# A change to a kernel

A Trainium2 kernel in raw Bass. Each change is traced through the code before it is run; then its result is given, and at the end why.

## The inputs

From the reference program:

~~~python
D_MODEL = 1024
BATCH = 1
SEQ = 512
DEPTH = 1
POOL_WIDTH = D_MODEL // 2
POOL_WINDOWS = (2, 4, 8, 16)
N_POOL_GROUPS = len(POOL_WINDOWS)
POOL_GROUP = POOL_WIDTH // N_POOL_GROUPS
N_HEADS = 8
HEAD_DIM = 64
ATTN_WIDTH = N_HEADS * HEAD_DIM
MOBA_BLOCK = 256
MOBA_TOPK = 3
Q_CHUNK = 32
D_FF = 4 * D_MODEL
N_BRANCHES = 2
IN_WIDTH = POOL_WIDTH + 3 * ATTN_WIDTH + N_BRANCHES * D_MODEL
EPS = 1e-6
NEG = -1e30
CHUNK = 64
D_CONV = D_MODEL
CONV_WIDTH = 31
SSM_EXPAND = 2
D_INNER = SSM_EXPAND * D_MODEL
N_SSM_HEADS = D_INNER // HEAD_DIM
D_STATE = 128
N_GROUPS = 4
SSM_CONV_WIDTH = 4
D_XBC = D_INNER + 2 * N_GROUPS * D_STATE
D_FF_2 = ((8 * D_MODEL // 3 + 255) // 256) * 256
IN_COLS = 2 * D_CONV + D_INNER + D_XBC + N_SSM_HEADS + 2 * D_MODEL
NORM_EPS = 1e-6
LN_EPS = 1e-5
_drawn_inputs = setup_inputs
def setup_inputs(seed=0):
    out = dict(first_inputs(seed))
    for name, value in second_inputs(seed + 1).items():
        if name != "x":
            out[name + "_2"] = value
    return out
def setup_inputs(seed=0):
    import zlib
    import numpy as np
    out = dict(_drawn_inputs(seed))
    spreads = {}
    factors = {'norm_mix_pre': 2.92,
     'b_gate': 8.0,
     'pool_scale': 3.743,
     'norm_mix_post': 3.606,
     'norm_mlp_pre': 4.129,
     'norm_mlp_post': 12.375,
     'b_ada_mix_2': 8.0,
     'norm_mix_w_2': 3.515,
     'conv_dw_b_2': 42.42,
     'conv_ln_w_2': 24.13,
     'conv_ln_b_2': 200.0,
     'ssm_conv_b_2': 59.146,
     'd_skip_2': 200.0,
     'ssm_norm_w_2': 18.254,
     'b_ada_ffn_2': 24.077,
     'norm_ffn_w_2': 8.0}
    for name, (base, spread) in spreads.items():
        noise = np.random.default_rng([zlib.crc32(name.encode()), seed]).standard_normal(out[name].shape)
        drawn = base * np.exp(spread * noise) if base else spread * noise
        out[name] = __import__('jax').numpy.asarray(drawn.astype(out[name].dtype))
    for name, factor in factors.items():
        out[name] = (out[name] * factor).astype(out[name].dtype)
    return out
~~~

## The kernel

This version passes the check below. Parts that the changes do not touch are left out, as marked.

~~~python
from contextlib import ExitStack
import numpy as np
import concourse.bass as bass
from concourse import mybir
F32 = mybir.dt.float32
F32R = mybir.dt.float32r
ACT = mybir.ActivationFunctionType
ALU = mybir.AluOpType
AX = mybir.AxisListType
P = 128
S = 512
D = 1024
KC = D // P
# ... lines 14 to 16 left out
QT = S // P
PANEL = 16 * P
MASKED = 1e33
LOW_PIECES = 4
# ... lines 21 to 23 left out
CONV_TAPS = 31
# ... lines 25 to 36 left out
P_WOUT = P_BRANCH + 4
P_MLP = P_WOUT + 4
# ... lines 39 to 50 left out
T_WOUT = T_BRANCH + 16
T_MLP = T_WOUT + 8
# ... lines 53 to 59 left out
T_FFN = T_WOUT2 + 8
# ... lines 61 to 77 left out
def build(nc, x_in, w_in, cols_in, poolw_in, ada_in, c_in, out):
# ... lines 79 to 84 left out
    with ExitStack() as ctx:
# ... lines 86 to 89 left out
        gemm_bank = [ctx.enter_context(nc.psum_tensor(f"gemm_bank{b}", [P, S], F32)) for b in range(4)]
        aux = [ctx.enter_context(nc.psum_tensor(f"aux_bank{b}", [P, S], F32)) for b in range(4)]
        raw = [sb(f"w_raw{s}", [P, PANEL]) for s in range(2)]
        whi = [sb(f"w_hi{s}", [P, PANEL], F32R) for s in range(2)]
        wlo = [sb(f"w_lo{s}", [P, PANEL], F32R) for s in range(2)]
        h = sb("h", [P, KC, S])
        a_hi = sb("a_hi", [P, KC, S], F32R)
        a_raw = sb("a_raw", [P, KC, S])
        a_lo = nc.alloc_sbuf_tensor_at("a_lo", [P, KC, S], F32R, offset=nc.sbuf_base - KC * S * 4)
        CHUNK = S * 4
        b_at = nc.sbuf_base
        scratch = sb("scratch", [P, 16, S])
        b_hi = nc.alloc_sbuf_tensor_at("b_hi", [P, KC, S], F32R, offset=b_at)
        b_lo = nc.alloc_sbuf_tensor_at("b_lo", [P, KC, S], F32R, offset=b_at + KC * CHUNK)
        b_raw = scratch[:, KC:2 * KC, :]
        arena_at = nc.sbuf_base
        arena = sb("arena", [P, 32, S])
# ... lines 107 to 139 left out
        sq_acc = acc31[:, 0, :]
# ... lines 141 to 157 left out
        shift_row = arena[0:2, 28, 0:2 * P]
# ... lines 159 to 180 left out
        y_sq = [sq[:, 0, :], sq[:, 1, :], tmp[:, 0, :], tmp[:, 1, :]]
        r_row = acc31[:, 1, :]
        cross = acc31[:, 1, :]
        cross_sum = row_b[:, 1, :]
        gained_sq = [tmp[:, 0, :], tmp[:, 1, :]]
        gained_sum = acc31[:, 0, :]
# ... lines 187 to 193 stand in the diff
        ident = sb("ident", [P, P])
        ones = sb("ones", [P, P])
        eps = sb("eps", [P, 2])
        table_out = sb("table_out", [P, 8])
        slopes = sb("slopes", [P, HEADS])
        recip_count = sb("recip_count", [P, 16])
# ... lines 200 to 205 left out
        w_hi_ready = sem("w_hi_ready")
        w_lo_ready = sem("w_lo_ready")
        tile_done = sem("tile_done")
        bank_free = [sem(f"bank_free{b}") for b in range(4)]
# ... lines 210 to 220 left out
        sq_ready = sem("sq_ready")
        sum_done = sem("sum_done")
# ... lines 223 to 229 left out
        a_hi_ready = sem("a_hi_ready")
        a_lo_ready = sem("a_lo_ready")
        b_hi_ready = sem("b_hi_ready")
        b_lo_ready = sem("b_lo_ready")
# ... lines 234 to 250 left out
        relu_ready = sem("relu_ready")
# ... lines 252 to 280 left out
        sq_total = sem("sq_total")
# ... lines 282 to 347 left out
        NEW_ORDER = (0, 1, 2, 4, 6, 3, 5, 7)
# ... lines 349 to 358 left out
        def _(sp):
# ... lines 360 to 368 left out
            with sp.Fori(1, P_END // 2) as i:
                for s in range(2):
                    sp.wait_ge(w_lo_ready, 2 * i + s - 1)
                    sp.dma_start(raw[s][:, :], w_in[bass.ds(2 * i + s, 1)].rearrange("a p n -> (a p) n")) \
                        .then_inc(w_loaded[s], 16)
            if P_END % 2:
                sp.wait_ge(w_lo_ready, P_END - 2)
                sp.dma_start(raw[0][:, :], w_in[P_END - 1]).then_inc(w_loaded[0], 16)
            parts = [(0, k, k + 2) for k in (0, 2, 4, 6)] + [(1, 0, 2), (1, 2, 4), (1, 4, 6), (1, 6, 7), (1, 7, 8)]
            for n, first, end in parts:
                sp.wait_ge(out_raw, KC * n + end)
                sp.dma_start(out[:, first:end, HALF[n]], a_raw[:, first:end, HALF[n]]).then_inc(out_done, 16)
            sp.wait_ge(out_done, 16 * len(parts))
        @block.gpsimd
        def _(pool):
            pool.memset(ones[:, :], 1.0).then_inc(const_step, 1)
            pool.wait_ge(const_step, 1)
            pool.affine_select(out=ident[:, :], in_=ones[:, :], compare_op=ALU.is_equal, fill=0.0, base=0,
# ... lines 387 to 394 left out
            pool.affine_select(out=causal[:, :], in_=ones[:, :], compare_op=ALU.is_ge, fill=0.0, base=0,
                               pattern=[[1, P]], channel_multiplier=-1).then_inc(consts, 1)
            def low_parts(i, s, pieces=range(LOW_PIECES)):
                if 0 in pieces:
                    pool.wait_ge(w_loaded[s], 16 * i + 16)
                    pool.wait_ge(w_hi_ready, 2 * i + s + 1)
                for q in pieces:
                    w = slice(q * PANEL // LOW_PIECES, (q + 1) * PANEL // LOW_PIECES)
                    ins = pool.tensor_tensor(wlo[s][:, w], raw[s][:, w], whi[s][:, w].bitcast(F32), ALU.subtract)
                    if q == LOW_PIECES - 1:
                        ins.then_inc(w_lo_ready, 1)
            def panels_of(at, until):
                with pool.Fori(at, until) as i:
                    low_parts(i, 0)
                    low_parts(i, 1)
# ... lines 410 to 422 stand in the diff
                pool.tensor_tensor(h[:, k, :], h[:, k, :], step3[k % 3], ALU.add).then_inc(h_ready, 1)
            panels_of(P_DT // 2 + 1, P_CONV // 2)
            low_parts(P_CONV // 2, 0)
            for k in range(1, 4):
                pool.wait_ge(sq_ready, SQ_LN + k + 1)
                if k >= 2:
                    pool.wait_ge(ln_low_step, k - 1)
                pool.tensor_tensor(ln_sq[:, 0, :], ln_sq[:, 0, :], ln_sq[:, k, :], ALU.add).then_inc(ln_low_step, 1)
            low_parts(P_CONV // 2, 1)
            panels_of(P_CONV // 2 + 1, P_END // 2)
            if P_END % 2:
                low_parts(P_END // 2, 0)
        @block.tensor
        def _(pe):
            def high_products(bank, slot, blocks, hi, lo, ready=None, of=slice(None)):
                for n, (blk, k) in list(enumerate(blocks))[of]:
                    if ready is not None:
                        pe.wait_ge(ready[0], ready[1] + n)
                    w = slice(blk * P, blk * P + P)
                    pe.matmul(gemm_bank[bank][:, :], whi[slot][:, w], hi[:, k, :], start=(n == 0), stop=False)
                    pe.matmul(gemm_bank[bank][:, :], whi[slot][:, w], lo[:, k, :], start=False, stop=False)
            def low_products(bank, slot, blocks, hi):
                last = len(blocks) - 1
                for n, (blk, k) in enumerate(blocks):
                    mm = pe.matmul(gemm_bank[bank][:, :], wlo[slot][:, blk * P:blk * P + P], hi[:, k, :],
                                   start=False, stop=(n == last))
                mm.then_inc(tile_done, 1)
            def tile_high(i, panel, t, p_it, t_it, blocks, hi, lo, ready=None, first=False, of=slice(None)):
                if first:
                    pe.wait_ge(w_hi_ready, panel + p_it * i + 1)
                pe.wait_ge(bank_free[t % 4], t // 4 + 1 + (t_it // 4) * i)
                high_products(t % 4, panel % 2, blocks, hi, lo, ready, of)
            def tile_low(i, panel, t, p_it, blocks, hi, first=False):
                if first:
                    pe.wait_ge(w_lo_ready, panel + p_it * i + 1)
                low_products(t % 4, panel % 2, blocks, hi)
            def tile(i, panel, t, p_it, t_it, blocks, hi, lo, ready=None, first=False):
                tile_high(i, panel, t, p_it, t_it, blocks, hi, lo, ready, first)
                tile_low(i, panel, t, p_it, blocks, hi, first)
            def tile_pair(tiles, hi, lo, hi_ready, lo_ready, low_weights_first):
                for n in range(len(tiles[0][5])):
                    pe.wait_ge(hi_ready[0], hi_ready[1] + n)
                    for i, panel, t, p_it, t_it, blocks in tiles:
                        blk, k = blocks[n]
                        w = slice(blk * P, blk * P + P)
                        if n == 0:
                            pe.wait_ge(w_hi_ready, panel + p_it * i + 1)
                            pe.wait_ge(bank_free[t % 4], t // 4 + 1 + (t_it // 4) * i)
                        pe.matmul(gemm_bank[t % 4][:, :], whi[panel % 2][:, w], hi[:, k, :], start=(n == 0), stop=False)
                        if low_weights_first:
                            if n == 0:
                                pe.wait_ge(w_lo_ready, panel + p_it * i + 1)
                            pe.matmul(gemm_bank[t % 4][:, :], wlo[panel % 2][:, w], hi[:, k, :], start=False, stop=False)
                if not low_weights_first:
                    for i, panel, t, p_it, t_it, blocks in tiles:
                        pe.wait_ge(w_lo_ready, panel + p_it * i + 1)
                        for blk, k in blocks:
                            pe.matmul(gemm_bank[t % 4][:, :], wlo[panel % 2][:, blk * P:blk * P + P], hi[:, k, :],
                                      start=False, stop=False)
                last = len(tiles[0][5]) - 1
                for n in range(last + 1):
                    pe.wait_ge(lo_ready[0], lo_ready[1] + n)
                    for i, panel, t, p_it, t_it, blocks in tiles:
                        blk, k = blocks[n]
                        mm = pe.matmul(gemm_bank[t % 4][:, :], whi[panel % 2][:, blk * P:blk * P + P], lo[:, k, :],
                                       start=False, stop=(n == last))
                        if n == last:
                            mm.then_inc(tile_done, 1)
            def wide(j):
                return [(2 * k + j % 2, k) for k in range(KC)]
            def spread(n):
                pe.wait_ge(rinv_ready, n + 1)
                for j in range(QT):
                    mm = pe.matmul(aux[1][:, j * P:(j + 1) * P], rinv[:, j:j + 1].to_broadcast([P, P]), ident[:, :],
                                   start=True, stop=True)
                mm.then_inc(r_ready, 1)
# ... lines 499 to 502 left out
            def first_pair():
# ... lines 504 to 507 left out
                def highs(n):
                    if n < FIRST_PIECES - 1:
                        pe.wait_ge(w_part_ready, n + 1)
                    else:
                        pe.wait_ge(w_hi_ready, 1)
                    for k in chunks(n):
                        pe.wait_ge(a_hi_ready, k + 1)
# ... lines 515 to 517 left out
                def lows(n):
                    for k in chunks(n):
                        pe.wait_ge(a_lo_ready, k + 1)
                        for t in range(2):
                            pe.matmul(gemm_bank[t][:, :], whi[0][:, block(k, t)], a_lo[:, k, :], start=False, stop=False)
                def low_weights(n):
                    last = n == FIRST_PIECES - 1
                    if last:
                        pe.wait_ge(w_lo_ready, 1)
                    else:
                        pe.wait_ge(w_low_part, n + 1)
                    for t in range(2):
# ... lines 530 to 532 left out
                        if last:
                            mm.then_inc(tile_done, 1)
# ... lines 535 to 540 left out
            def first_sums():
# ... lines 542 to 545 left out
                mm.then_inc(sum_done, 1)
            def pair_of_heads(i, first):
# ... lines 548 to 582 left out
                def values():
                    pe.wait_ge(t_read, 9 * i + 9)
                    pe.wait_ge(b_lo_ready, i + 1)
# ... lines 586 to 646 left out
            with pe.Fori(0, 2) as i:
                tile_pair([(i, P_WOUT, T_WOUT + j, 2, 4, wide(j)) for j in range(2)], a_hi, a_lo,
                          (a_hi_ready, KC + 1), (a_lo_ready, KC + 1), True)
                for j in range(2, 4):
                    tile(i, P_WOUT + j // 2, T_WOUT + j, 2, 4, wide(j), a_hi, a_lo, first=j % 2 == 0)
# ... lines 652 to 654 left out
            def sums_of_sum(steps, squares_made=None):
# ... lines 656 to 660 left out
                for n, of in enumerate(parts):
                    for j in range(QT):
                        mm = pe.matmul(aux[0][:, j:j + 1], of[:, j * P:(j + 1) * P], ones[:, 0:1],
                                       start=(n == 0 and j == 0), stop=(n == len(parts) - 1 and j == QT - 1),
                                       skip_group_check=True)
                mm.then_inc(sum_done, 1)
            def keep_products(bank, count):
                for _ in range(count):
                    pe.matmul(aux[bank][:, :], whi[P_MLP % 2][:, 0:P], whi[P_MLP % 2][:, 0:S], start=True, stop=True)
            pe.wait_ge(w_hi_ready, P_MLP + 1)
            keep_products(1, 6)
            sums_of_sum(9)
            keep_products(1, 3)
            spread(1)
            for j in range(QT):
# ... lines 676 to 696 stand in the diff
                for j in range(2, 8):
                    tile(i, P_MLP + 4 + j // 2, T_MLP + 8 + j, 8, 16, wide(j), b_hi, b_lo, first=j % 2 == 0)
            def sums_of_parts():
                pe.wait_ge(sq_sum_step, 17)
                pe.wait_ge(gained_step, KC - 2)
                pe.wait_ge(cross_step, 2 * (KC - 2) + 1)
                for n, of in ((0, sq_sum), (1, gained_sum), (2, cross_sum)):
                    for j in range(QT):
                        mm = pe.matmul(aux[0][:, 3 * j + n:3 * j + n + 1], of[:, j * P:(j + 1) * P], ones[:, 0:1],
                                       start=(n == 0 and j == 0), stop=False, skip_group_check=True)
                mm.then_inc(early_sums, 1)
            def sums_of_last():
                pe.wait_ge(cross_step, 2 * (KC - 2) + 2)
                for j in range(QT):
                    pe.matmul(aux[0][:, 3 * j + 2:3 * j + 3], cross[:, j * P:(j + 1) * P], ones[:, 0:1],
                              start=False, stop=False, skip_group_check=True)
                pe.wait_ge(ysq_ready, 16)
                for j in range(QT):
                    mm = pe.matmul(aux[0][:, 3 * j:3 * j + 2], sq[:, 1, j * P:(j + 1) * P], one_gain2[:, :],
                                   start=False, stop=(j == QT - 1), skip_group_check=True)
                mm.then_inc(sum_done, 2)
            mlp(0, True)
            with pe.Fori(1, MLP_GROUPS) as i:
                mlp(i, False)
# ... lines 721 to 723 left out
            spread(3)
# ... lines 725 to 730 left out
            def first_three():
                three = [(P_DT, T_DT, 0), (P_GRP, T_GRP, 0), (P_GRP, T_GRP + 1, 1)]
                for k in range(KC):
                    pe.wait_ge(a_hi_ready, 3 * KC + k + 1)
                    for panel, t, j in three:
                        w = slice((2 * k + j) * P, (2 * k + j + 1) * P)
                        if k == 0:
                            pe.wait_ge(w_hi_ready, panel + 1)
                            pe.wait_ge(bank_free[t % 4], t // 4 + 1)
                        pe.matmul(gemm_bank[t % 4][:, :], whi[panel % 2][:, w], a_hi[:, k, :], start=(k == 0), stop=False)
                        if k == 0:
                            pe.wait_ge(w_lo_ready, panel + 1)
                        pe.matmul(gemm_bank[t % 4][:, :], wlo[panel % 2][:, w], a_hi[:, k, :], start=False, stop=False)
                for tiles in (three[:1], three[1:]):
                    for k in range(KC):
                        pe.wait_ge(a_lo_ready, 3 * KC + k + 1)
                        for panel, t, j in tiles:
# ... lines 748 to 750 left out
                            if k == KC - 1:
                                mm.then_inc(tile_done, 1)
# ... lines 753 to 872 left out
            def token_sums(parts, signal):
                for n, of in enumerate(parts):
                    for j in range(QT):
                        mm = pe.matmul(aux[0][:, j:j + 1], of[:, j * P:(j + 1) * P], ones[:, 0:1],
                                       start=(n == 0 and j == 0), stop=(n == len(parts) - 1 and j == QT - 1),
                                       skip_group_check=True)
# ... lines 879 to 882 left out
            pe.matmul(aux[1][:, :], ones[:, :], u_sum, start=True, stop=True).then_inc(mean_spread, 1)
# ... lines 884 to 944 left out
            def first_ffn_pair():
                slot = P_FFN % 2
                for k in range(KC):
                    pe.wait_ge(a_hi_ready, A_USE_FFN + k + 1)
                    for t in (T_FFN, T_FFN + 1):
                        w = slice((2 * k + t - T_FFN) * P, (2 * k + t - T_FFN + 1) * P)
                        if k == 0:
                            pe.wait_ge(w_hi_ready, P_FFN + 1)
                            pe.wait_ge(bank_free[t % 4], t // 4 + 1)
                        pe.matmul(gemm_bank[t % 4][:, :], whi[slot][:, w], a_hi[:, k, :], start=(k == 0), stop=False)
                        if k == 0:
                            pe.wait_ge(w_lo_ready, P_FFN + 1)
                        pe.matmul(gemm_bank[t % 4][:, :], wlo[slot][:, w], a_hi[:, k, :], start=False, stop=False)
                    if k == 4:
# ... lines 959 to 962 left out
                        mm.then_inc(sum_done, 1)
# ... lines 964 to 971 left out
                for k in range(KC):
                    pe.wait_ge(a_lo_ready, A_USE_FFN + k + 1)
                    for t in (T_FFN, T_FFN + 1):
# ... lines 975 to 977 left out
                        if k == KC - 1:
                            mm.then_inc(tile_done, 1)
# ... lines 980 to 1015 left out
            def low_half(bank, half):
# ... lines 1017 to 1019 left out
                mm.then_inc(tile_done, 1)
# ... lines 1021 to 1034 left out
            pe.wait_ge(w_hi_ready, p_last + 1)
# ... lines 1036 to 1039 left out
            pe.wait_ge(w_lo_ready, p_last + 1)
# ... lines 1041 to 1043 left out
            last_sums(sq[:, 1, :], (0, 1), True).then_inc(sum_done, 1)
# ... lines 1045 to 1052 left out
            last_sums(sq[:, 1, :], (2, 3), True).then_inc(sum_done, 1)
# ... lines 1054 to 1056 left out
        def _(act):
            def round_weights(i, panel, p_it, tile_t, t_it):
                act.wait_ge(w_loaded[panel % 2], 16 * (panel // 2 + 1) + 16 * (p_it // 2) * i)
                if tile_t:
                    act.wait_ge(tile_done, tile_t + t_it * i)
                act.activation(whi[panel % 2][:, :], raw[panel % 2][:, :], ACT.Copy).then_inc(w_hi_ready, 1)
# ... lines 1063 to 1067 left out
            def roots(n, sem_, value, e=0):
                act.wait_ge(sem_, value)
# ... lines 1070 to 1074 left out
            def first_square(k):
                act.activation(first_sq[:, k, :], h[:, k, :], ACT.Square).then_inc(sq_ready, 1)
# ... lines 1077 to 1079 left out
            for n in range(FIRST_PIECES):
                part = first_piece(n)
                act.wait_ge(w_part_loaded[n] if n < FIRST_PIECES - 1 else w_loaded[0], 16)
                act.activation(whi[0][:, part], raw[0][:, part], ACT.Copy) \
                    .then_inc(w_part_ready if n < FIRST_PIECES - 1 else w_hi_ready, 1)
                for k in (2 * n, 2 * n + 1):
                    act.wait_ge(x_loaded[k], 16)
                    act.activation(a_hi[:, k, :], h[:, k, :], ACT.Identity, scale=col("norm_mix_pre", k)) \
                        .then_inc(a_hi_ready, 1)
# ... lines 1089 to 1093 left out
            with act.Fori(0, PAIRS) as i:
# ... lines 1095 to 1118 left out
                act.activation(chunk(b_hi, i), aux[3][:, :], ACT.Copy).then_inc(b_hi_ready, 1)
# ... lines 1120 to 1122 left out
            for m in range(KC):
# ... lines 1124 to 1126 left out
                act.wait_ge(tile_done, T_BRANCH + m + 1)
                act.activation(y_attn[:, m, :], gemm_bank[m % 4][:, :], ACT.Copy).then_inc(bank_free[m % 4], 1)
                if m % 4 == 3:
                    round_weights(0, P_BRANCH + 2 + m // 4, 0, T_BRANCH + m + 1, 0)
            for g4 in range(4):
                act.wait_ge(einsum_done, g4 + 1)
                act.activation(b_hi[:, 4 + g4, :], aux[g4][:, :], ACT.Identity, scale=col("pool_scale", g4)) \
                    .then_inc(b_hi_ready, 1)
            for m in range(KC):
                act.wait_ge(m_ready, m + 1)
                act.activation(a_hi[:, m, :], a_raw[:, m, :], ACT.Copy).then_inc(a_hi_ready, 1)
                if m % 4 == 3:
                    round_weights(0, P_WOUT + m // 4, 0, T_BRANCH + 8 + m + 1, 0)
# ... lines 1140 to 1143 left out
            for i in range(2):
                for j in range(4):
                    act.wait_ge(tile_done, T_WOUT + 4 * i + j + 1)
                    act.wait_ge(sq_sum_step, 4 * i + max(j, 1))
                    act.activation(sq[:, j % 2, :], gemm_bank[(T_WOUT + j) % 4][:, :], ACT.Square).then_inc(ysq_ready, 1)
                    act.activation(chunk(y, 4 * i + j), gemm_bank[(T_WOUT + j) % 4][:, :], ACT.Identity,
                                   scale=col("norm_mix_post", 4 * i + j)).then_inc(bank_free[(T_WOUT + j) % 4], 1)
                    if 4 * i + j in (1, 3, 5):
                        round_weights(i, P_WOUT + 2 + j // 2, 2, T_WOUT + j + 1, 4)
            roots(1, sum_done, 2)
            round_weights(0, P_MLP + 1, 0, T_MLP, 0)
            act.wait_ge(r_second, 1)
            act.activation(r_row, aux[0][:, :], ACT.Copy).then_inc(r_copied, 1)
            for n, k in enumerate(NEW_ORDER):
# ... lines 1158 to 1166 stand in the diff
                act.wait_ge(ada_used, ADA_PIECES * i + n)
                load_ada(ADA_PIECES * i + n + ADA_SLOTS - 1, (n + ADA_SLOTS - 1) % ADA_SLOTS)
            def mlp(i, first, last):
# ... lines 1170 to 1176 stand in the diff
                    if first and j in (1, 2):
                        load_ada(j + 1, j + 1)
                    if 1 <= n < ADA_PIECES - ADA_DOWN[not first] and not (last and n > ADA_PIECES - ADA_SLOTS):
                        next_ada(i, n)
                    if first and j == 1:
                        round_weights(0, P_MLP + 3, 0, T_MLP + 4, 0)
                    elif j % 2 == 1 and not (first and j == 3):
                        round_weights(i, P_MLP + 2 + j // 2, 8, t + 1, 16)
                for j in range(8):
                    t = T_MLP + 8 + j
                    late = ADA_DOWN[not first]
                    if j <= late and not last:
                        next_ada(i, ADA_PIECES - late + j)
                    if last:
                        act.wait_ge(y_step, 8 * i + j + 1)
                        act.wait_ge(sq_sum_step, 10 + max(j - 1, 0))
                        act.activation(sq[:, j % 2, :], y[:, j, :], ACT.Square).then_inc(ysq_ready, 1)
                        if j < KC - 1:
                            if j >= 3:
                                act.wait_ge(gained_step, j - 2)
                            act.activation(gained_sq[j % 2] if j else gained_part, y[:, j, :], ACT.Square,
                                           scale=col("norm_mlp_post", j)).then_inc(sq_ready, 1)
                    if j % 2 == 1:
                        round_weights(i, P_MLP + 6 + j // 2, 8, t + 1, 16)
            mlp(0, True, False)
            with act.Fori(1, MLP_GROUPS - 1) as i:
                mlp(i, False, False)
            mlp(MLP_GROUPS - 1, False, True)
            act.wait_ge(sum_done, 4)
# ... lines 1206 to 1209 left out
            def operand_shifted(n, shift):
                for k in range(KC):
                    act.wait_ge(pre_raw, KC * (n - 2) + k + 1)
                    act.activation(a_hi[:, k, :], a_raw[:, k, :], ACT.Identity, bias=mod[:, shift + k:shift + k + 1]) \
                        .then_inc(a_hi_ready, 1)
# ... lines 1215 to 1218 left out
            act.wait_ge(tile_done, T_DT + 1)
# ... lines 1220 to 1233 left out
            def ssm_group(i, first, last):
                def grp_round(j):
                    round_weights(i, P_GRP + j // 2 + 2, 8, T_GRP + j + 1, 16)
                def bank_of(j):
                    act.wait_ge(tile_done, T_GRP + 16 * i + j + 1)
# ... lines 1239 to 1356 left out
            for k in range(KC):
                act.wait_ge(centered, k + 1)
                act.activation(ln_sq[:, k, :], conv_u[:, k, :], ACT.Square).then_inc(sq_ready, 1)
# ... lines 1360 to 1364 left out
            def store_gate(j):
                t = T_GATE + j
                act.wait_ge(tile_done, t + 1)
                act.activation(g_ssm[:, j, :], gemm_bank[t % 4][:, :], ACT.Copy).then_inc(bank_free[t % 4], 1)
            def silu_value(k):
                value = b_raw[:, k, :]
                act.wait_ge(b_hi_ready, B_USE_CONV + k + 1)
                act.activation(value, value, ACT.Silu, bias=col("conv_ln_b", k)).then_inc(ln_silu, 1)
            def silu_operand(k):
                act.wait_ge(ln_raw, k + 1)
                act.activation(b_hi[:, k, :], b_raw[:, k, :], ACT.Silu, bias=col("conv_ln_b", k)).then_inc(b_hi_ready, 1)
# ... lines 1376 to 1390 left out
            def group_squares(m):
                for k in range(4 * m, 4 * m + 4):
                    if m and k == 4 * m:
                        act.wait_ge(sq_read, m)
                    act.activation(y_sq[k % 4], y_ssm[:, k, :], ACT.Square).then_inc(sq_ready, 1)
# ... lines 1396 to 1412 left out
            for m in range(2):
                for j in range(2):
                    t = T_GATE2 + 2 * m + j
                    act.wait_ge(tile_done, t + 1)
# ... lines 1417 to 1419 left out
                for k in range(4 * m, 4 * m + 4):
                    act.wait_ge(yop_raw, k + 1)
                    act.activation(b_hi[:, k, :], b_raw[:, k, :], ACT.Copy).then_inc(b_hi_ready, 1)
            for k in range(KC):
                act.wait_ge(yop_raw, KC + k + 1)
                act.activation(a_hi[:, k, :], a_raw[:, k, :], ACT.Copy).then_inc(a_hi_ready, 1)
            for m in range(4):
                for j in range(2):
                    t = T_SSM + 2 * m + j
                    act.wait_ge(tile_done, t + 1)
                    act.activation(ssm_out[:, 2 * m + j, :], gemm_bank[t % 4][:, :], ACT.Copy).then_inc(bank_free[t % 4], 1)
                after(P_SSM + m, T_SSM + 2 * m)
            for m in range(4):
                for k in range(2 * m, 2 * m + 2):
                    act.wait_ge(merged, k + 1)
                    act.activation(b_hi[:, k, :], b_raw[:, k, :], ACT.Copy).then_inc(b_hi_ready, 1)
# ... lines 1436 to 1439 left out
            for k in range(KC):
                act.wait_ge(h_ready, 2 * KC + k + 1)
                act.wait_ge(sq_sum_step, 18 + max(k - 1, 0))
                act.activation(sq[:, k % 2, :], h[:, k, :], ACT.Square).then_inc(ysq_ready, 1)
                act.activation(a_hi[:, k, :], h[:, k, :], ACT.Identity, scale=gain2[:, KC + k:KC + k + 1]) \
                    .then_inc(a_hi_ready, 1)
# ... lines 1446 to 1455 left out
            def ffn_up(grp, i, j, p_it, t_it, n_it):
                p, t = P_FFN + grp * (FC + 8) + j, T_FFN + grp * (2 * FC + 8) + 2 * j
                n = FC * grp + j + n_it * i
                if grp or j:
                    act.wait_ge(tile_done, t + t_it * i + 1)
# ... lines 1461 to 1474 left out
            for grp in range(FFN_GROUPS):
# ... lines 1476 to 1482 left out
                for k in range(KC if grp < FFN_GROUPS - 1 else KC - 1):
                    if grp == FFN_GROUPS - 1:
                        act.wait_ge(h_ready, 4 * KC + k + 1)
                        act.wait_ge(sq_sum_step, 26 + max(k - 1, 0))
                        act.activation(sq[:, k % 2, :], h[:, k, :], ACT.Square).then_inc(ysq_ready, 1)
                    if p0 + k + 2 < P_END:
                        round_weights(0, p0 + k + 2, 0, t0 + k + 1, 0)
            for n, half in enumerate(HALF):
# ... lines 1491 to 1494 left out
                act.activation(sq[:, 1, half], h[:, KC - 1, half], ACT.Square).then_inc(ysq_ready, 1)
                act.wait_ge(sum_done, 8 + n)
# ... lines 1497 to 1499 left out
        def _(dve):
# ... lines 1501 to 1505 left out
            def normed_shifted(n, q, base, part):
# ... lines 1507 to 1512 left out
                for k in range(KC):
                    dve.wait_ge(a_hi_ready, base + k + 1)
                    dve.scalar_tensor_tensor(a_lo[:, k, :], a_raw[:, k, :],
                                             mod[:, 24 * part + k:24 * part + k + 1], a_hi[:, k, :].bitcast(F32),
                                             ALU.add, ALU.subtract).then_inc(a_lo_ready, 1)
            def low_parts(use, gain, chunks=range(KC)):
                for k in chunks:
                    dve.wait_ge(a_hi_ready, use + k + 1)
                    dve.scalar_tensor_tensor(a_lo[:, k, :], h[:, k, :], col(gain, k), a_hi[:, k, :].bitcast(F32),
                                             ALU.mult, ALU.subtract).then_inc(a_lo_ready, 1)
            def root_row(n):
# ... lines 1524 to 1527 left out
                dve.tensor_copy(r_row, aux[1][:, :]).then_inc(r_row_ready, 1)
                dve.wait_ge(r_row_ready, n // 2 + 1)
            for b in range(4):
                dve.sem_inc(bank_free[b], 1)
            dve.sem_inc(b_lo_ready, 1)
# ... lines 1533 to 1538 left out
            for n in range(FIRST_PIECES):
# ... lines 1540 to 1543 left out
                dve.wait_ge(w_hi_ready if last else w_part_ready, 1 if last else n + 1)
                ins = dve.tensor_tensor(wlo[0][:, part], raw[0][:, part], whi[0][:, part].bitcast(F32), ALU.subtract)
                ins.then_inc(w_lo_ready if last else w_low_part, 1)
# ... lines 1547 to 1549 left out
            dve.tensor_tensor(sq_acc, first_sq[:, 6, :], first_sq[:, 7, :], ALU.add).then_inc(added[0], 1)
            for k in range(6):
                dve.wait_ge(sq_ready, k + 1)
                dve.wait_ge(added[0], k + 1)
                dve.tensor_tensor(sq_acc, sq_acc, first_sq[:, k, :], ALU.add).then_inc(added[0], 1)
            dve.sem_inc(sq_ready, 2)
            dve.wait_ge(w_hi_ready, 2)
# ... lines 1557 to 1559 left out
            ins.then_inc(w_lo_ready, 1)
# ... lines 1561 to 1564 left out
            with dve.Fori(0, PAIRS) as i:
                def store(j, dst):
                    dve.wait_ge(tile_done, 8 * i + j + 1)
                    dve.tensor_tensor(dst, gemm_bank[j % 4][:, :], r_row, ALU.mult).then_inc(bank_free[j % 4], 1)
                dve.wait_ge(tile_done, 8 * i + 1)
# ... lines 1570 to 1605 left out
                dve.tensor_tensor(chunk(b_lo, i), aux[3][:, :], chunk(b_hi, i).bitcast(F32), ALU.subtract) \
                    .then_inc(b_lo_ready, 1)
            steps = 0
            dve.wait_ge(bank_free[3], 1 + 2 * PAIRS)
            for g in range(4):
# ... lines 1611 to 1631 left out
                dve.scalar_tensor_tensor(pool_x[:, g, w - 1:S], src[:, w - 1:S], 1.0 / w, pool_x[:, g, w - 1:S],
                                         ALU.mult, ALU.subtract).then_inc(win_ready, 1)
# ... lines 1634 to 1639 left out
            for g in range(4):
                dve.wait_ge(b_hi_ready, 4 + g + 1)
                dve.scalar_tensor_tensor(b_lo[:, 4 + g, :], aux[g][:, :], col("pool_scale", g),
                                         b_hi[:, 4 + g, :].bitcast(F32), ALU.mult, ALU.subtract).then_inc(b_lo_ready, 1)
            gated_attention(KC - 1)
            dve.wait_ge(gate_ready, 2 * KC)
            for m in range(KC):
                bank = gemm_bank[m % 4][:, :]
                dve.wait_ge(tile_done, T_BRANCH + 8 + m + 1)
                dve.tensor_tensor(bank, gates[:, m, :], bank, ALU.mult).then_inc(m_step, 1)
                dve.wait_ge(m_step, KC + m + 1)
                dve.tensor_tensor(a_raw[:, m, :], gates[:, 8 + m, :], bank, ALU.add).then_inc(m_ready, 1)
                dve.wait_ge(m_ready, m + 1)
                dve.sem_inc(bank_free[m % 4], 1)
                for k in range(max(m - 1, 0), m if m < KC - 1 else KC):
                    dve.wait_ge(a_hi_ready, KC + k + 1)
                    dve.tensor_tensor(a_lo[:, k, :], a_raw[:, k, :], a_hi[:, k, :].bitcast(F32), ALU.subtract) \
                        .then_inc(a_lo_ready, 1)
# ... lines 1658 to 1667 left out
            dve.wait_ge(a_lo_ready, 16)
            for n, k in enumerate(NEW_ORDER):
# ... lines 1670 to 1673 left out
                    step = bank
                else:
                    dve.wait_ge(pool_scaled, n - 4)
                    step = pool_step[k]
                dve.tensor_tensor(h[:, k, :], h[:, k, :], step, ALU.add).then_inc(h_ready, 1)
            dve.sem_inc(post_step, 3)
# ... lines 1680 to 1688 stand in the diff
            dve.tensor_tensor(sq_acc, aux[3][:, :], new_sq[0], ALU.add).then_inc(sq_total, 1)
            root_row(2)
            def ada_product(i, n):
                w, m = ada_w[n % ADA_SLOTS], 3 * (n // 2)
                def whole_tile(at, m):
                    return dve.tensor_tensor_reduce(w[:, at:at + D], w[:, at:at + D], c_row, 1.0, 0.0, ALU.mult, ALU.add,
                                                    mod_part[:, m:m + 1])
# ... lines 1696 to 1708 left out
                dve.wait_ge(ada_used, ADA_PIECES * i + ADA_PIECES)
                dve.tensor_tensor(mod[:, bass.ds(12 * i, 12)] if not isinstance(i, int) else mod[:, 12 * i:12 * i + 12],
                                  mod_part[:, :],
                                  cols[:, bass.ds(COLS["b_ada"] + 12 * i, 12)], ALU.add).then_inc(mod_ready, 1)
            def mlp(i, first, last):
                for j in range(8):
# ... lines 1715 to 1729 stand in the diff
                    dve.wait_ge(tile_done, t + 16 * i + 1)
                    if first:
                        dve.tensor_copy(y[:, j, :], bank).then_inc(y_step, 1)
                    else:
                        dve.tensor_tensor(y[:, j, :], y[:, j, :], bank, ALU.add).then_inc(y_step, 1)
                    dve.wait_ge(y_step, 8 * i + j + 1)
                    dve.sem_inc(bank_free[t % 4], 1)
# ... lines 1737 to 1745 left out
                    if last and j < 7:
# ... lines 1747 to 1754 left out
                        if j:
                            dve.wait_ge(sq_ready, 2 * KC + j + 1)
# ... lines 1757 to 1760 left out
                    if last and j == KC - 2:
                        dve.wait_ge(mod_ready, MLP_GROUPS)
                        for part, name in enumerate(("norm_mix_w", "norm_ffn_w")):
                            dve.scalar_tensor_tensor(gain2[:, KC * part:KC * part + KC],
                                                     mod[:, 24 * part + KC:24 * part + 2 * KC], 1.0,
                                                     cols[:, COLS[name]:COLS[name] + KC], ALU.add, ALU.mult) \
# ... lines 1767 to 1774 stand in the diff
            mlp(MLP_GROUPS - 1, False, True)
            def summed(n):
                return aux[0][:, 0:3 * QT].rearrange("p (j n) -> p j n", n=3)[:, :, n]
            def added_part(k):
                if k >= 3:
                    dve.wait_ge(h_ready, KC + k - 2)
                dve.scalar_tensor_tensor(step3[k % 3], y[:, k, :], col("norm_mlp_post", k), aux[1][:, :],
                                         ALU.mult, ALU.mult).then_inc(post_step, 1)
            def new_operand(k):
                dve.wait_ge(h_ready, KC + k + 1)
                dve.scalar_tensor_tensor(a_raw[:, k, :], h[:, k, :], gain2[:, k:k + 1], aux[2][:, :],
# ... lines 1786 to 1809 left out
            for k in range(KC):
                dve.wait_ge(a_hi_ready, 3 * KC + k + 1)
                dve.scalar_tensor_tensor(a_lo[:, k, :], a_raw[:, k, :], mod[:, k:k + 1], a_hi[:, k, :].bitcast(F32),
                                         ALU.add, ALU.subtract).then_inc(a_lo_ready, 1)
# ... lines 1814 to 1835 left out
            def keep_sums():
# ... lines 1837 to 1839 left out
                dve.tensor_tensor(win_t[:, :], aux[2][:, P:2 * P], cum_t[:, :], ALU.subtract).then_inc(last_ready, 1)
                dve.tensor_copy(cum[:, :], aux[3][0:SSM_HEADS, :]).then_inc(cum_step, 1)
            def ssm_group(i, first, last):
                def done(j):
                    dve.wait_ge(tile_done, T_GRP + 16 * i + j + 1)
# ... lines 1845 to 1870 left out
                for q in range(2):
# ... lines 1872 to 1876 left out
                    dve.sem_inc(freed(2 * q), 1)
# ... lines 1878 to 1986 left out
            for k in range(KC + 2):
# ... lines 1988 to 1990 left out
                if k >= 7:
                    dve.wait_ge(sq_ready, SQ_LN + k - 1)
# ... lines 1993 to 2006 left out
            for k in range(KC):
                dve.wait_ge(ln_silu, k + 1)
                dve.tensor_tensor(b_lo[:, k, :], b_raw[:, k, :], b_hi[:, k, :].bitcast(F32),
                                  ALU.subtract).then_inc(b_lo_ready, 1)
            gated_outputs(GROUPS - 1)
            for k in range(KC):
                t = T_CONV + k
                if k % 2 == 0:
                    for n in range(1, 4):
                        dve.wait_ge(sq_ready, 4 * KC + 2 * k + n)
# ... lines 2017 to 2020 left out
                dve.wait_ge(tile_done, t + 1)
# ... lines 2022 to 2025 left out
            def y_operand(first, value, hi, hi_sem, hi_base, lo, lo_sem, spreads):
# ... lines 2027 to 2031 left out
                for k in range(KC):
                    dve.wait_ge(hi_sem, hi_base + k + 1)
                    dve.tensor_tensor(lo[:, k, :], value[:, k, :], hi[:, k, :].bitcast(F32),
                                      ALU.subtract).then_inc(lo_sem, 1)
            dve.wait_ge(ln_silu, KC)
            dve.wait_ge(tile_done, T_GATE2)
            y_operand(8, b_raw, b_hi, b_hi_ready, B_USE_SSM, b_lo, b_lo_ready, 2)
            dve.wait_ge(tile_done, T_SSM)
            dve.wait_ge(b_lo_ready, B_USE_SSM + 1 + KC)
            y_operand(0, a_raw, a_hi, a_hi_ready, A_USE_SSM, a_lo, a_lo_ready, 4)
            for k in range(KC + 1):
                if k < KC:
                    t = T_SSM + 8 + k
                    t1 = T_SSM + k
                    dve.wait_ge(tile_done, t + 1)
# ... lines 2047 to 2053 left out
                if k >= 1:
                    dve.wait_ge(b_hi_ready, B_USE_WOUT + k)
                    dve.tensor_tensor(b_lo[:, k - 1, :], b_raw[:, k - 1, :], b_hi[:, k - 1, :].bitcast(F32),
                                      ALU.subtract).then_inc(b_lo_ready, 1)
            def add_gated(k, t, part, n, done_count):
                dve.wait_ge(tile_done, done_count)
# ... lines 2060 to 2065 left out
                dve.sem_inc(bank_free[t % 4], 1)
# ... lines 2067 to 2071 left out
            def plain_low(k):
                dve.wait_ge(a_hi_ready, A_USE_FFN + k + 1)
                dve.scalar_tensor_tensor(a_lo[:, k, :], h[:, k, :], gain2[:, KC + k:KC + k + 1],
                                         a_hi[:, k, :].bitcast(F32), ALU.mult, ALU.subtract).then_inc(a_lo_ready, 1)
# ... lines 2076 to 2099 left out
            def first_ffn_up():
                gate, value = gemm_bank[T_FFN % 4][:, :], gemm_bank[(T_FFN + 1) % 4][:, :]
# ... lines 2102 to 2213 left out
def columns(v):
# ... lines 2215 to 2224 left out
    wide = v["conv_dw_w_2"].reshape(CONV_TAPS, KC, P).transpose(2, 1, 0)
# ... lines 2226 to 2255 left out
~~~

## The check

Each version is built for the chip and then run in the instruction-level simulator with its race detector on. The run must end, and the outputs must be finite and agree with the reference within bounds. A version can fail by a data race, a semaphore race, a deadlock, NaN or inf, wrong values, a read of memory that it has not written, or a refusal by the build. The simulator fills memory that was never written with NaN and refuses most reads of bytes that still belong to an earlier tile.

## Change 1, to the kernel above

~~~diff
--- before.py
+++ after.py
@@ -187,7 +187,8 @@
         gained_part, cross_part, sq_part = [aux[b][:, :] for b in (1, 2, 3)]
         step3 = [tmp[:, 0, :], tmp[:, 1, :], acc31[:, 0, :]]
         pool_step = {3: arena[:, 20, :], 5: arena[:, 21, :], 7: arena[:, 22, :]}
-        new_sq = [arena[:, 23 + n, :] for n in range(7)] + [arena[:, 20, :]]
+        new_sq = [arena[:, 23 + n, :] for n in range(7)] + [aux[3][:, :]]
+        first_relu = a_raw[:, 0, :]
         cols = sb("cols", [P, NCOL])
         poolw = sb("poolw", [P, 4, P])
         u_sum = poolw[:, :, :].rearrange("p g n -> p (g n)")
@@ -410,13 +411,14 @@
             pool.wait_ge(w_lo_ready, 2)
             panels_of(1, P_MLP // 2)
             low_parts(P_MLP // 2, 0)
-            low_parts(P_MLP // 2, 1, (0, 1))
+            low_parts(P_MLP // 2, 1, (0,))
             pool.wait_ge(r_copied, 1)
             for k in (3, 5, 7):
                 pool.tensor_tensor(pool_step[k], y[:, k, :], r_row, ALU.mult).then_inc(pool_scaled, 1)
-            low_parts(P_MLP // 2, 1, (2, 3))
             pool.wait_ge(sq_ready, KC + 2)
             pool.tensor_tensor(new_sq[0], new_sq[0], new_sq[1], ALU.add).then_inc(pool_pair, 1)
+            pool.wait_ge(a_lo_ready, 3 * KC)
+            low_parts(P_MLP // 2, 1, (1, 2, 3))
             panels_of(P_MLP // 2 + 1, P_DT // 2 + 1)
             for k in range(KC):
                 pool.wait_ge(post_step, KC + k + 1)
@@ -676,21 +678,51 @@
                 mm = pe.matmul(aux[0][:, j * P:(j + 1) * P], rinv[:, j:j + 1].to_broadcast([P, P]), ident[:, :],
                                start=True, stop=True)
             mm.then_inc(r_second, 1)
+            def first_four():
+                def product(j, k, weights, operand, start=False, stop=False):
+                    w = slice((2 * k + j % 2) * P, (2 * k + j % 2 + 1) * P)
+                    return pe.matmul(gemm_bank[(T_MLP + j) % 4][:, :], weights[(P_MLP + j // 2) % 2][:, w], operand[:, k, :],
+                                     start=start, stop=stop)
+                for n, k in enumerate(NEW_ORDER):
+                    pe.wait_ge(a_hi_ready, 2 * KC + n + 1)
+                    for j in range(4):
+                        if n == 0:
+                            pe.wait_ge(w_hi_ready, P_MLP + j // 2 + 1)
+                            pe.wait_ge(bank_free[(T_MLP + j) % 4], (T_MLP + j) // 4 + 1)
+                        product(j, k, whi, a_hi, start=(n == 0))
+                        if j < 2:
+                            if n == 0:
+                                pe.wait_ge(w_lo_ready, P_MLP + 1)
+                            product(j, k, wlo, a_hi)
+                for n, k in enumerate(NEW_ORDER):
+                    pe.wait_ge(a_lo_ready, 2 * KC + n + 1)
+                    for j in range(2):
+                        mm = product(j, k, whi, a_lo, stop=(n == KC - 1))
+                        if n == KC - 1:
+                            mm.then_inc(tile_done, 1)
+                for k in NEW_ORDER:
+                    product(2, k, whi, a_lo)
+                for k in NEW_ORDER[:KC // 2]:
+                    product(3, k, whi, a_lo)
+                pe.wait_ge(sq_total, 6)
+                for j in range(QT):
+                    mm = pe.matmul(aux[0][:, j:j + 1], sq_acc[:, j * P:(j + 1) * P], ones[:, 0:1],
+                                   start=(j == 0), stop=(j == QT - 1), skip_group_check=True)
+                mm.then_inc(sum_done, 1)
+                for k in NEW_ORDER[KC // 2:]:
+                    product(3, k, whi, a_lo)
+                tile_low(0, P_MLP + 1, T_MLP + 2, 8, wide(2), a_hi, first=True)
+                spread(2)
+                tile_low(0, P_MLP + 1, T_MLP + 3, 8, wide(3), a_hi)
             def mlp(i, first):
-                order = NEW_ORDER if first else range(KC)
-                tile_pair([(i, P_MLP, T_MLP + j, 8, 16, [(2 * k + j, k) for k in order]) for j in range(2)], a_hi, a_lo,
-                          (a_hi_ready, 2 * KC + 1), (a_lo_ready, 2 * KC + 1), True)
-                tile_high(i, P_MLP + 1, T_MLP + 2, 8, 16, wide(2), a_hi, a_lo, first=True)
                 if first:
-                    pe.wait_ge(sq_total, 6)
-                    for j in range(QT):
-                        mm = pe.matmul(aux[0][:, j:j + 1], sq_acc[:, j * P:(j + 1) * P], ones[:, 0:1],
-                                       start=(j == 0), stop=(j == QT - 1), skip_group_check=True)
-                    mm.then_inc(sum_done, 1)
-                tile_low(i, P_MLP + 1, T_MLP + 2, 8, wide(2), a_hi, first=True)
-                if first:
-                    spread(2)
-                for j in range(3, 8):
+                    first_four()
+                else:
+                    tile_pair([(i, P_MLP, T_MLP + j, 8, 16, wide(j)) for j in range(2)], a_hi, a_lo,
+                              (a_hi_ready, 2 * KC + 1), (a_lo_ready, 2 * KC + 1), True)
+                    for j in range(2, 4):
+                        tile(i, P_MLP + 1, T_MLP + j, 8, 16, wide(j), a_hi, a_lo, first=j % 2 == 0)
+                for j in range(4, 8):
                     tile(i, P_MLP + j // 2, T_MLP + j, 8, 16, wide(j), a_hi, a_lo, first=j % 2 == 0)
                 tile_pair([(i, P_MLP + 4, T_MLP + 8 + j, 8, 16, wide(j)) for j in range(2)], b_hi, b_lo,
                           (b_hi_ready, KC + KC * i + 1), (b_lo_ready, 1 + KC + KC * i + 1), False)
@@ -1158,9 +1190,12 @@
                 act.wait_ge(h_ready, n + 1)
                 act.activation(a_hi[:, k, :], h[:, k, :], ACT.Identity, scale=col("norm_mlp_pre", k)) \
                     .then_inc(a_hi_ready, 1)
-                act.activation(new_sq[n], h[:, k, :], ACT.Square).then_inc(sq_ready, 1)
+                if n < 5:
+                    act.activation(new_sq[n], h[:, k, :], ACT.Square).then_inc(sq_ready, 1)
+            for n in (7, 5, 6):
+                act.activation(new_sq[n], h[:, NEW_ORDER[n], :], ACT.Square).then_inc(sq_ready, 1)
+            round_weights(0, P_MLP + 2, 0, T_MLP + 2, 0)
             roots(2, sum_done, 3)
-            round_weights(0, P_MLP + 2, 0, T_MLP + 2, 0)
             load_ada(0, 0)
             load_ada(1, 1)
             def next_ada(i, n):
@@ -1170,7 +1205,7 @@
                 for j in range(8):
                     t = T_MLP + j
                     act.wait_ge(relu_ready, 8 * i + j + 1)
-                    bank = gemm_bank[t % 4][:, :]
+                    bank = first_relu if first and j == 0 else gemm_bank[t % 4][:, :]
                     act.activation(b_hi[:, j, :], bank, ACT.Square).then_inc(b_hi_ready, 1)
                     act.activation(bank, bank, ACT.Square).then_inc(act_step, 1)
                     n = j - ADA_FIRST if first else j
@@ -1680,9 +1715,9 @@
             for n, k in enumerate(NEW_ORDER):
                 low_parts(2 * KC + n - k, "norm_mlp_pre", (k,))
             dve.wait_ge(sq_ready, 2 * KC)
-            dve.tensor_tensor(aux[3][:, :], new_sq[2], new_sq[3], ALU.add).then_inc(sq_total, 1)
-            for n in range(4, KC):
-                dve.wait_ge(sq_total, n - 3)
+            for n in range(2, KC - 1):
+                if n > 2:
+                    dve.wait_ge(sq_total, n - 2)
                 dve.tensor_tensor(aux[3][:, :], aux[3][:, :], new_sq[n], ALU.add).then_inc(sq_total, 1)
             dve.wait_ge(pool_pair, 1)
             dve.wait_ge(sq_total, 5)
@@ -1715,15 +1750,20 @@
                     t = T_MLP + j
                     dve.wait_ge(tile_done, t + 16 * i + 1)
                     bank = gemm_bank[t % 4][:, :]
-                    dve.scalar_tensor_tensor(bank, bank, 0.0, r_row, ALU.max, ALU.mult).then_inc(relu_ready, 1)
+                    value = first_relu if first and j == 0 else bank
+                    dve.scalar_tensor_tensor(value, bank, 0.0, r_row, ALU.max, ALU.mult).then_inc(relu_ready, 1)
+                    if first and j == 0:
+                        dve.wait_ge(relu_ready, 1)
+                        dve.sem_inc(bank_free[t % 4], 1)
                     n = j - ADA_FIRST if first else j
                     if 0 <= n < ADA_PIECES - ADA_DOWN[not first]:
                         ada_product(i, n)
                     dve.wait_ge(act_step, 8 * i + j + 1)
-                    dve.tensor_tensor(b_lo[:, j, :], bank, b_hi[:, j, :].bitcast(F32), ALU.subtract) \
+                    dve.tensor_tensor(b_lo[:, j, :], value, b_hi[:, j, :].bitcast(F32), ALU.subtract) \
                         .then_inc(b_lo_ready, 1)
-                    dve.wait_ge(b_lo_ready, 1 + KC + KC * i + j + 1)
-                    dve.sem_inc(bank_free[t % 4], 1)
+                    if not (first and j == 0):
+                        dve.wait_ge(b_lo_ready, 1 + KC + KC * i + j + 1)
+                        dve.sem_inc(bank_free[t % 4], 1)
                 for j in range(8):
                     t = T_MLP + 8 + j
                     bank = gemm_bank[t % 4][:, :]
@@ -1767,8 +1807,8 @@
                                 .then_inc(gain2_ready, 1)
             dve.wait_ge(c_ready, 1)
             dve.wait_ge(params_loaded, 16)
+            mlp(0, True, False)
             dve.tensor_tensor(one_gain2[:, 1:2], col("norm_mlp_post", KC - 1), col("norm_mlp_post", KC - 1), ALU.mult)
-            mlp(0, True, False)
             with dve.Fori(1, MLP_GROUPS - 1) as i:
                 mlp(i, False, False)
             dve.memset(sq_part, 0.0).then_inc(sq_sum_step, 1)
~~~

### Trace

1. Hunks in the diff's order.
- Names: `new_sq[7]` moves from `arena[:, 20, :]` to `aux[3]`; new `first_relu = a_raw[:, 0, :]`.
- Pool: low part of panel P_MLP+1 is split as piece 0, then pieces 1 to 3 after the pair sum and a new wait `a_lo_ready >= 3*KC`.
- PE: new `first_four()` handles tiles T_MLP..T_MLP+3 in group 0. It touches `gemm_bank` 0..3, `aux[0]`, `aux[1]`, tile_done, sum_done and sq_total. Later groups use `tile_pair` plus `tile` for j=2,3.
- ACT: squares are issued in the order 0..4, 7, 5, 6; `round_weights(P_MLP+2)` goes before `roots(2)`; for group 0, j=0, both squares read `first_relu`.
- DVE sum: accumulates `aux[3] += new_sq[n]` for n=2..6.
- DVE mlp: group 0, j=0 writes relu*r into `first_relu`, frees the bank right after `relu_ready`, and reads `first_relu` for `b_lo`.
- The `one_gain2` product moves after `mlp(0, ...)`.

2. Does the square sum still count to 6? n=2 gives sq_total 1. n=3 waits 1 and gives 2; n=4 waits 2 and gives 3; n=5 gives 4; n=6 waits 4 and gives 5. Then `dve.wait_ge(sq_total, 5)` and the `sq_acc` add give 6, which matches `pe.wait_ge(sq_total, 6)`. Terms: `aux[3]` holds square 7, then 2..6 are added, and `new_sq[0]` already includes square 1 from Pool. All eight are present.

3. Who writes `aux[3]` before DVE reads it? ACT does, for n=7, after its loop waited `h_ready` 8, so all the h additions are finished. DVE first touches it for the sum after `dve.wait_ge(sq_ready, 2 * KC)`, which needs all eight squares. The write is F32, legal in PSUM, and each DVE add has one PSUM input. Pool waits `sq_ready >= KC + 2`; the first two squares are n=0 and n=1, so the reordered tail does not affect it.

4. Can the new Pool wait hang? `a_lo_ready` reaches 24 when DVE finishes `low_parts(2 * KC + n - k, ...)`. That needs `a_hi_ready` 24 from ACT, which needs `h_ready` 8; three of those adds need `pool_scaled`, which Pool increments before the new wait. PE needs `w_lo_ready >= P_MLP + 1` at n=0, from `low_parts(P_MLP // 2, 0)`, issued earlier. `w_lo_ready >= P_MLP + 2` is needed only at the first `tile_low`. No cycle appears there.

5. Does ACT's earlier `round_weights(0, P_MLP + 2, 0, T_MLP + 2, 0)` stall? It waits tile_done T_MLP+2. PE gives both increments at the last n of the second loop, needing a_hi and a_lo but no root. The raw panel load needs w_lo_ready P_MLP+1, already met. `whi[0]` is overwritten only once tiles 0 and 1 have been completed, and the remaining products use slot 1. `roots(2, sum_done, 3)` then gets its sum from PE, so this also progresses.

6. PE banks in `first_four`: at n=0 each j waits its own `bank_free`. The temporary `bank` used by DVE for n<5 is chosen in left-out lines (1670 to 1673), so its identity cannot be settled here. tile_done increments come in order: tile 0, 1, then 2 and 3 from `tile_low`.

7. What memory is `first_relu`? The allocation reads
`a_raw = sb("a_raw", [P, KC, S])` followed by `a_lo = nc.alloc_sbuf_tensor_at("a_lo", ..., offset=nc.sbuf_base - KC * S * 4)`.
KC*S*4 = 8*512*4 = 16384 bytes per partition, exactly the size of `a_raw`, which has just been allocated. So `a_lo` starts where `a_raw` starts, and `a_raw[:, 0, :]` is the same 2048 bytes as `a_lo[:, 0, :]`. The scratch/`b_lo`/`b_raw` layout follows the same in-place scheme.

8. Is `a_lo[:, 0, :]` dead when `first_relu` is written? Group 0's `for j in range(4, 8): tile(i, P_MLP + j // 2, T_MLP + j, ..., a_hi, a_lo, ...)` issues `pe.matmul(..., whi[slot][:, w], lo[:, k, :], ...)` starting at k=0. Later groups' `tile_pair` and `tile` calls read a_lo again, and their base `(a_lo_ready, 2 * KC + 1)` has no i term, so nothing refills it between groups. The low operand is live through the whole MLP. The answer is no.

9. Is DVE's first write ordered with PE's reads? Reads by tiles 0..3 precede `spread(2)` in PE order. DVE's relu comes after `root_row(2)`, whose copied row comes from that spread (its waits are left out). Tile T_MLP+4 uses bank 0 and waits `bank_free[0] >= (T_MLP+4)//4 + 1`. The increment for it is the new `dve.sem_inc(bank_free[t % 4], 1)`, after `dve.wait_ge(relu_ready, 1)`. So that DVE write is ordered before tile 4's read, though the read gets relu values instead of the low part.

10. Is ACT's write ordered? After relu_ready 1, ACT issues `act.activation(b_hi[:, j, :], bank, ACT.Square)` and `act.activation(bank, bank, ACT.Square).then_inc(act_step, 1)`, with `bank = first_relu`. The second writes the bytes of `a_lo[:, 0, :]`. PE's tile T_MLP+4 waits `w_hi_ready` P_MLP+3, supplied by the round now before `roots(2)`, and `bank_free[0]`, supplied after relu_ready and before any act_step wait. At n=0 its second matmul reads `a_lo[:, 0, :]`. No wait of PE covers act_step 1, and ACT has no wait for that PE read. In the old form the freeing came after `b_lo_ready`, behind act_step, and the value lay in PSUM. The write and read are now unordered: a data race in SBUF.

11. Remaining places. `b_lo[:, 0, :]` reads `value` after `act_step` 1, so it sees the squared value. ACT's j=1 round of P_MLP+3 waits tile_done T_MLP+4, reached after the last `tile_low`. The moved `one_gain2` product keeps its `params_loaded` wait ahead and its PE use is at the end of the last group. Neither adds a fault.

12. Weighing: even if ACT won the timing, tiles 4..7 and all later groups would multiply by relu-squared data in k=0 of the low operand, giving wrong values at the end. The unordered ACT write against tile T_MLP+4's read comes first, in group 0, and no printed semaphore closes it. The forecast is a data race on the bytes shared by `a_raw[:, 0, :]` and `a_lo[:, 0, :]`, with wrong values behind it.

Verdict before the run: it fails with a data race (chance of passing: 4 in 100).

### Result

The version read memory that it had not written, or went out of bounds.

~~~text
RuntimeError: Attempt to read data for sbuf tensor a_lo_49 (id: 15) accessed memory that's potentially conflicting with
  - a_raw (line 87, 
~~~

## Trying a fix

Steps 7 to 9 found it: `a_raw` in the message, cut after "line 87,", is the 2048 bytes of `first_relu`, and `a_lo_49` is the low operand that PE still reads. The repair needs another buffer: `poolw`, separately allocated, idle between the pooling products and `u_sum`.

~~~diff
--- before.py
+++ after.py
@@ -189,8 +189,8 @@
         pool_step = {3: arena[:, 20, :], 5: arena[:, 21, :], 7: arena[:, 22, :]}
         new_sq = [arena[:, 23 + n, :] for n in range(7)] + [aux[3][:, :]]
-        first_relu = a_raw[:, 0, :]
         cols = sb("cols", [P, NCOL])
         poolw = sb("poolw", [P, 4, P])
         u_sum = poolw[:, :, :].rearrange("p g n -> p (g n)")
+        first_relu = u_sum
         ident = sb("ident", [P, P])
         ones = sb("ones", [P, P])
~~~

The view has 4 * 128 = 512 F32 columns, so it holds one tile and needs no new space or count. DVE has already waited for `b_hi` values made from the pooling products, and `u_sum` likely comes only after the MLP. `a_lo` keeps its bytes for every group. The risks are a left-out use of `poolw` and the unseen temporary `bank` of lines 1670 to 1673, which `first_four` might now overwrite earlier. A pass is likely. Chance of passing: 77 in 100.

The patched version passed the check.

The run confirms that `poolw` can hold the value in this check; the patched version was not run on a chip. The patch cures the fault, adds no wait and keeps the early release of the bank. The try calls `a_raw` "the 2048 bytes of `first_relu`", which is too small: `a_raw` is 16384 bytes per partition, and `first_relu` was its first 2048. That `poolw` is "idle" was a guess at left-out lines.

## Why change 1 failed

The deciding rule is the check's own: it refuses most reads of bytes that still belong to an earlier tile, and the read by a matmul here is refused. Before the change the value stayed in its PSUM bank, which was freed only after `b_lo_ready`, so the low operand was untouched. A chip would be harmed: by the code, tile T_MLP+4 and the later MLP tiles that read `a_lo` would multiply the high weights of chunk 0 by the relu value or its square in place of the low part (not run).

The trace in hindsight. Steps 7 and 8 reached the cause. Step 12 went wrong in ranking it: "The unordered ACT write against tile T_MLP+4's read comes first". Step 9 had already shown the DVE write ordered before that read, and then treated it only as wrong values. The stated check refuses most reads of bytes that belong to an earlier tile, and the ordered write makes the bytes of `a_lo[:, 0, :]` belong to `a_raw` before that read on every schedule. The race in step 10 is a further consequence, which the failing run did not report. The patched version has neither it nor the wrong values of step 12, since the DVE and ACT writes go to `u_sum`, a view of `poolw`, which neither tile T_MLP+4 nor the MLP tiles after it read.

To carry over. When a change parks a temporary in a buffer that a second tensor name overlays, work out the shared bytes and find the last read through the other name. If an ordered write precedes such a read, and the bytes are not written again through the other name in between, expect this check's ownership refusal as well as any race.
